# A change to a kernel

A Trainium2 kernel in Tile. Each change is traced through the code before it is run; then its result is given, and at the end why.

## The inputs

From the reference program:

~~~python
D_MODEL = 1024
BATCH = 1
SEQ = 256
DEPTH = 2
N_MIXERS = 2
N_POOL_GROUPS = 4
POOL_GROUP = D_MODEL // N_POOL_GROUPS
POOL_WINDOWS = (2, 4, 8, 16)
N_HEADS = 16
QK_NOPE = 64
QK_ROPE = 32
V_HEAD = 64
Q_LORA = D_MODEL // 4
KV_LORA = D_MODEL // 8
ROPE_THETA = 10000.0
D_FF = 11 * D_MODEL // 4
Q_BLOCK = 128
EPS = 1e-6
N_MOD = 9
N_POOL_LAYERS = (DEPTH + 1) // 2
N_MLA_LAYERS = DEPTH // 2
ATTN_SCALE = (QK_NOPE + QK_ROPE) ** -0.5
kernel_name = "hybrid_pool_mla_macaron_encoder"
_drawn_inputs = setup_inputs
def setup_inputs(seed: int = 0) -> dict:
    key = jax.random.key(seed)
    ks = jax.random.split(key, 20)
    n = jax.random.normal
    f32 = jnp.float32
    return {
        "x": n(ks[0], (BATCH, SEQ, D_MODEL), f32),
        "c": n(ks[1], (BATCH, D_MODEL), f32),
        "ada_w": n(ks[2], (DEPTH, D_MODEL, N_MOD * D_MODEL), f32) * (0.5 * D_MODEL ** -0.5),
        "ada_b": n(ks[3], (DEPTH, N_MOD * D_MODEL), f32) * 0.01,
        "norm_g": 1.0 + 0.05 * n(ks[4], (DEPTH, 6, D_MODEL), f32),
        "ffn_w_in": n(ks[5], (DEPTH, 2, D_MODEL, 2 * D_FF), f32) * D_MODEL ** -0.5,
        "ffn_w_out": n(ks[6], (DEPTH, 2, D_FF, D_MODEL), f32) * D_FF ** -0.5,
        "pool_w": n(ks[7], (N_POOL_LAYERS, N_POOL_GROUPS, POOL_GROUP, POOL_GROUP), f32) * POOL_GROUP ** -0.5,
        "pool_b": n(ks[8], (N_POOL_LAYERS, N_POOL_GROUPS, POOL_GROUP), f32) * 0.01,
        "pool_scale": 1.0 + 0.05 * n(ks[9], (N_POOL_LAYERS, D_MODEL), f32),
        "mla_w_in": n(ks[10], (N_MLA_LAYERS, D_MODEL, Q_LORA + KV_LORA + QK_ROPE), f32) * D_MODEL ** -0.5,
        "mla_q_norm": 1.0 + 0.05 * n(ks[11], (N_MLA_LAYERS, Q_LORA), f32),
        "mla_kv_norm": 1.0 + 0.05 * n(ks[12], (N_MLA_LAYERS, KV_LORA), f32),
        "mla_w_uq": n(ks[13], (N_MLA_LAYERS, Q_LORA, N_HEADS, QK_NOPE + QK_ROPE), f32) * Q_LORA ** -0.5,
        "mla_w_uk": n(ks[14], (N_MLA_LAYERS, KV_LORA, N_HEADS, QK_NOPE), f32) * KV_LORA ** -0.5,
        "mla_w_uv": n(ks[15], (N_MLA_LAYERS, KV_LORA, N_HEADS, V_HEAD), f32) * KV_LORA ** -0.5,
        "mla_w_o": n(ks[16], (N_MLA_LAYERS, N_HEADS * V_HEAD, D_MODEL), f32) * (N_HEADS * V_HEAD) ** -0.5,
    }
def setup_inputs(seed=0):
    import zlib
    import numpy as np
    out = dict(_drawn_inputs(seed))
    spreads = {}
    factors = {'pool_b': 4.215, 'mla_q_norm': 5.6}
    for name, (base, spread) in spreads.items():
        noise = np.random.default_rng([zlib.crc32(name.encode()), seed]).standard_normal(out[name].shape)
        drawn = base * np.exp(spread * noise) if base else spread * noise
        out[name] = __import__('jax').numpy.asarray(drawn.astype(out[name].dtype))
    for name, factor in factors.items():
        out[name] = (out[name] * factor).astype(out[name].dtype)
    return out
~~~

## The kernel

This version passes the check below. Parts that the changes do not touch are left out, as marked.

~~~python
import math
from contextlib import ExitStack
import numpy as np
import concourse.bass as bass
import concourse.tile as tile
from concourse import mybir
from concourse.masks import make_identity
from concourse._compat import with_exitstack
F32 = mybir.dt.float32
F32R = mybir.dt.float32r
AF = mybir.ActivationFunctionType
ALU = mybir.AluOpType
AX = mybir.AxisListType
P = 128
D = 1024
S = 256
NT = S // P
KD = D // P
# ... lines 19 to 56 left out
):
    nc = tc.nc
    PSUM = bass.MemoryType.PSUM
    cpool = ctx.enter_context(tc.tile_pool(name="const", bufs=1))
    hlp = ctx.enter_context(tc.tile_pool(name="hl", bufs=N_HL))
    rawp = ctx.enter_context(tc.tile_pool(name="raw", bufs=N_RAW))
    rowp = ctx.enter_context(tc.tile_pool(name="row", bufs=2))
    smallp = ctx.enter_context(tc.tile_pool(name="small", bufs=2))
    statp = ctx.enter_context(tc.tile_pool(name="stat", bufs=4))
    psum = ctx.enter_context(tc.tile_pool(name="psum", bufs=2, space=PSUM))
# ... lines 67 to 69 left out
        return rawp.tile([P, 2048], F32, tag="raw", name=name)
    def tr_tile(name):
        return psum.tile([P, 512], F32, tag="tr", name=name)
    def acc_tile(t, name):
        return [psum.tile([P, 512], F32, tag=f"acc{t}{hf}", name=f"{name}_{hf}", bufs=1) for hf in range(2)]
# ... lines 75 to 79 left out
    def mm3(ps, lh, ll, rh, rl, first, last):
        nc.tensor.matmul(ps, lhsT=lh, rhs=rh, start=first, stop=False)
        nc.tensor.matmul(ps, lhsT=lh, rhs=rl, start=False, stop=False)
        nc.tensor.matmul(ps, lhsT=ll, rhs=rh, start=False, stop=last)
# ... lines 84 to 123 left out
    class Bulk:
        def __init__(self):
# ... lines 126 to 130 left out
            self.after = []
        def add(self, key, load, high, low):
            self.tasks.append((key, load, high, low))
        def index(self, key):
            return next((i for i, t in enumerate(self.tasks) if t[0] == key), -1)
# ... lines 136 to 154 left out
        def high(self, key):
            i = self.index(key)
            self.advance()
            assert i < self.loaded
            self.high_to(i)
# ... lines 160 to 166 left out
        def low_part(self, key, a, b, last):
            assert self.tasks[self.done][0] == key
            self.tasks[self.done][3](a, b)
            if last:
                self.done += 1
                self.advance()
        def until(self, key):
            i = self.index(key)
            while self.done <= i:
                self.step()
# ... lines 177 to 180 left out
        def finish_pe(self, n=99):
            self.after += [f() for f in self.fin[:n]]
            self.fin = self.fin[n:]
        def finish(self, n=99):
            self.finish_pe(n)
            for f in self.after:
                f()
            self.after = []
    bulk = Bulk()
    def split_work(name, st, put, width=2048):
        def high(lo_=0, hi_=width):
            if lo_ == 0:
                st.append(hl_tile(f"{name}H"))
            nc.scalar.copy(st[1][:, lo_:hi_], st[0][:, lo_:hi_])
# ... lines 195 to 201 left out
        return high, low
    mods = {}
    held = {}
    def ada_vector(layer, m, finish, hold=None, prefetch=None):
        st = {}
        wv = ada_w[layer].rearrange("(p k) n -> p k n", k=KD)
        def load(q):
            def go():
                if q == 1 and prefetch is not None:
                    prefetch()
                raw = raw_tile(f"ada{layer}{m}{q}")
                nc.sync.dma_start(
                    raw.rearrange("p (k n) -> p k n", k=2), wv[:, 2 * q : 2 * q + 2, m * D : (m + 1) * D]
                )
                st[q] = raw
            return go
        def compute(q):
            def go():
                rv = st.pop(q).rearrange("p (k n) -> p k n", k=2)
                if q == 0:
                    st["acc"] = rowp.tile([P, D], F32, tag="acc", name=f"aacc{layer}{m}", bufs=3)
                acc = st["acc"]
                for j in range(2):
                    ada_step(acc, rv[:, j, :], 2 * q + j)
                if q == 3:
# ... lines 227 to 233 stand in the diff
        st = {}
        wv = ada_w[layer].rearrange("(p k) n -> p k n", k=KD)
        c0 = m * D + hf * 512
        def load(q):
            def go():
                raw = raw_tile(f"adah{m}{hf}{q}")
                nc.sync.dma_start(
                    raw.rearrange("p (k n) -> p k n", k=4), wv[:, 4 * q : 4 * q + 4, c0 : c0 + 512]
                )
                st[q] = raw
            return go
        def compute(q):
            def go():
                rv = st.pop(q).rearrange("p (k n) -> p k n", k=4)
                if m not in accs:
                    accs[m] = rowp.tile([P, D], F32, tag="acc", name=f"aacc{layer}{m}", bufs=3)
                acc = accs[m][:, hf * 512 : (hf + 1) * 512]
                for j in range(4):
                    ada_step(acc, rv[:, j, :], 4 * q + j)
                if q == 1:
                    bulk.fin.append(lambda: finish_cols(layer, m, range(hf * 4, hf * 4 + 4))(acc))
            return go
        return [(("adah", m, hf, q), load(q), None, compute(q)) for q in range(2)]
    def ada_step(acc, w, k):
        if k == 0:
            nc.vector.tensor_scalar(acc, w, sc[:, 0:1], None, op0=ALU.mult)
        else:
            nc.vector.scalar_tensor_tensor(acc, w, sc[:, k : k + 1], acc, op0=ALU.mult, op1=ALU.add)
    def finish_cols(layer, m, js=range(KD)):
        def go(acc):
            ps = tr_tile(f"ps_mod{layer}{m}")
            j0, n = js[0], len(js)
            for j in js:
                nc.tensor.matmul(
                    ps[:, j : j + 1],
                    lhsT=acc[:, (j - j0) * P : (j - j0 + 1) * P],
                    rhs=ones[:, 0:1],
                    start=True,
                    stop=True,
                )
            if (layer, m) not in mods:
                mods[layer, m] = cpool.tile([P, KD], F32, name=f"mod{layer}{m}")
            col = mods[layer, m][:, j0 : j0 + n]
            b = C_B + layer * 72 + m * KD + j0
            def after():
                nc.vector.tensor_add(col, ps[:, j0 : j0 + n], cols[:, b : b + n])
                if m % 3 == 1:
                    g = (layer * 6 + 2 * (m // 3)) * KD + j0
# ... lines 282 to 291 stand in the diff
        def prefetch():
            for hf in range(2):
                for ap in (
                    ada_b[layer : layer + 1, m * D + hf * 512 : m * D + (hf + 1) * 512],
                    norm_g[layer, 2 * sub + 1 : 2 * sub + 2, hf * 512 : (hf + 1) * 512],
                ):
                    r = rowp.tile([P, 512], F32, tag="bc", name="bc", bufs=4)
                    nc.sync.dma_start(r, ap.to_broadcast([P, 512]))
                    rows.append(r)
        def finish(acc, banks=None):
            dst = rowp.tile([P, D], F32, tag="G", name=f"G{layer}{sub}", bufs=1)
            mods[layer, m] = dst
            pss = banks or [tr_tile(f"ps_row{layer}{m}{hf}") for hf in range(2)]
            for hf in range(2):
                nc.tensor.matmul(pss[hf], lhsT=ones, rhs=acc[:, hf * 512 : (hf + 1) * 512], start=True, stop=True)
            def after(halves=(0, 1)):
                for hf in halves:
                    sl = slice(hf * 512, (hf + 1) * 512)
                    nc.vector.tensor_add(dst[:, sl], pss[hf], rows[2 * hf])
                    nc.vector.scalar_tensor_tensor(
                        dst[:, sl], dst[:, sl], 1.0, rows[2 * hf + 1], op0=ALU.add, op1=ALU.mult
                    )
            return after
        return ada_vector(layer, m, finish, hold, prefetch)
    def rstd(ss, k):
        ms = statp.tile([P, 1], F32, tag="ms", name="ms")
        nc.vector.scalar_tensor_tensor(ms, ss[:, 0:1], float(k * EPS), ss[:, 1:2], op0=ALU.add, op1=ALU.add)
        r = statp.tile([P, 1], F32, tag="r", name="r")
        nc.gpsimd.tensor_tensor(r, ms, mhalf, op=ALU.pow)
        return r
    def sumsq_half(ss, src, hf, scale):
        junk = rowp.tile([P, 512], mybir.dt.bfloat16, tag="junk", name="junk", bufs=1)
        nc.scalar.activation(
            junk, src, AF.Square, scale=scale, accum_out=ss[:, hf : hf + 1]
        )
    def post_norm(t, y, weight):
        ss = statp.tile([P, 2], F32, tag="ss", name="ss")
        for hf in range(2):
            sumsq_half(ss, y[hf], hf, (1.0 / 32.0) / weight)
        return rstd(ss, 1.0 / (weight * weight))
    def post_add(t, y, r, G, last=False):
        tmp = rowp.tile([P, D], F32, tag="xr", name=f"tmp{t}")
        s2 = None if last else statp.tile([P, 2], F32, tag="ss", name="s2")
        for hf in range(2):
            sl = slice(hf * 512, (hf + 1) * 512)
            nc.vector.scalar_tensor_tensor(tmp[:, sl], y[hf], r, G[:, sl], op0=ALU.mult, op1=ALU.mult)
            nc.vector.tensor_add(xt[t][:, sl], xt[t][:, sl], tmp[:, sl])
            if last:
                nc.sync.dma_start(out[0, t * P : (t + 1) * P, sl], xt[t][:, sl])
            else:
                sumsq_half(s2, xt[t][:, sl], hf, 1.0 / 32.0)
        return s2
# ... lines 344 to 350 stand in the diff
        return xr
    def turn_half(t, hf, xr):
        ps = tr_tile(f"ps_h{t}{hf}")
        for j in range(4):
            kk = hf * 4 + j
            nc.tensor.transpose(ps[:, j * P : (j + 1) * P], xr[:, kk * P : (kk + 1) * P], ident)
        return ps
    def mod_half(t, hf, ps, hT, layer, sub, on_act):
        A, B = mods[layer, 3 * sub + 1], mods[layer, 3 * sub]
        hh, hl = hT
        pv = ps.rearrange("p (j q) -> p j q", j=4)
        h = rowp.tile([P, 512], F32, tag="hs", name=f"hs{t}{hf}", bufs=4)
        hv = h.rearrange("p (j q) -> p j q", j=4)
        bsl = slice(hf * 4, hf * 4 + 4)
        if on_act:
            for j in range(4):
                kk = hf * 4 + j
                nc.scalar.activation(
                    hv[:, j, :], pv[:, j, :], AF.Identity, bias=B[:, kk : kk + 1], scale=A[:, kk : kk + 1]
                )
        else:
            nc.vector.tensor_mul(hv, pv, A[:, bsl].unsqueeze(2).to_broadcast([P, 4, P]))
            nc.vector.tensor_add(hv, hv, B[:, bsl].unsqueeze(2).to_broadcast([P, 4, P]))
        def high():
            if on_act:
                nc.vector.tensor_copy(hh[:, bsl, :], hv)
            else:
                nc.scalar.copy(hh[:, bsl, :], hv)
        def low():
            nc.vector.tensor_sub(hl[:, bsl, :], hv, hh[:, bsl, :].bitcast(F32))
        return high, low, h
    def new_hT(t):
        return hT_tile(t, "H", f"hTH{t}"), hT_tile(t, "L", f"hTL{t}")
    def pre(t, xr, layer, sub):
        hT = new_hT(t)
        h0, l0, _ = mod_half(t, 0, turn_half(t, 0, xr), hT, layer, sub, True)
        h1, l1, _ = mod_half(t, 1, turn_half(t, 1, xr), hT, layer, sub, False)
# ... lines 388 to 392 left out
    class FFN:
        def __init__(self, layer, fi):
            self.layer, self.fi = layer, fi
            self.wi, self.wo = {}, {}
            self.acc = {}
# ... lines 398 to 428 left out
        def plan(self, ada, first_chunk=0, extra_out=None):
            ada = list(ada)
            slots = list(range(max(1, first_chunk - 1), NCH - 1))
            per = {c: len(ada) * (i + 1) // len(slots) - len(ada) * i // len(slots) for i, c in enumerate(slots)}
            seq = []
            take = lambda n: [ada.pop(0) for _ in range(min(n, len(ada)))]
            if extra_out is not None:
                seq += [self.task_out(extra_out)]
            for c in range(first_chunk, NCH):
                if c == 2:
                    seq += [self.task_out(1)]
                seq += [self.task_in(c, 0), self.task_in(c, 1)]
                n = per.get(c - 1, 0)
                seq += take(n // 2)
                if c > 0 and c != 2:
                    seq += [self.task_out(c - 1)]
                seq += take(n - n // 2)
            seq += take(len(ada)) + [self.task_out(NCH - 1)]
            for t in seq:
                bulk.add(*t)
        def need_in(self, c, q):
            bulk.until(("wi", self.layer, self.fi, c, q))
        def high_in(self, c, q):
            bulk.high(("wi", self.layer, self.fi, c, q))
        def high_out(self, c):
            bulk.high(("wo", self.layer, self.fi, c))
        def need_out(self, c):
            bulk.until(("wo", self.layer, self.fi, c))
        def mm_in(self, ps, c, t, hT, ks):
            hh, hl = hT
            for k in ks:
                wh, wl = self.wi[c, k // 4]
                mm3(ps, hh[:, k, :], hl[:, k, :], wh[:, k % 4, :], wl[:, k % 4, :], k == 0, k == KD - 1)
# ... lines 462 to 467 left out
        def inn(self, c, t, hT):
            ps = psum.tile([P, 512], F32, tag="in", name=f"in{c}{t}")
# ... lines 470 to 474 left out
            for a in range(2):
                nc.tensor.transpose(ps[:, a * P : (a + 1) * P], g[:, a * P : (a + 1) * P], ident)
            gh = smallp.tile([P, 2, P], F32R, tag="gH", name=f"gH{c}{t}", bufs=3)
            gl = smallp.tile([P, 2, P], F32R, tag="gL", name=f"gL{c}{t}", bufs=3)
            split(gh, gl, ps[:, 0 : 2 * P].rearrange("p (a q) -> p a q", a=2))
            self.st[c, t] = (gh, gl)
        def outt(self, c, t):
            if t not in self.acc:
                self.acc[t] = acc_tile(t, f"acc{t}")
            acc = self.acc[t]
            gh, gl = self.st.pop((c, t))
            wh, wl = self.wo[c]
            parts = [
                (lhs, rhs, a, hf, c == 0 and a == 0 and i == 0, c == NCH - 1 and a == 1 and i == 2)
                for a in range(2)
                for i, (lhs, rhs) in enumerate(((gh, wh), (gh, wl), (gl, wh)))
                for hf in range(2)
            ]
            if c == NCH - 1:
                parts.sort(key=lambda p: p[3])
            for lhs, rhs, a, hf, f, l in parts:
# ... lines 496 to 502 stand in the diff
            self.need_in(1, 0)
            next(c1)
            self.need_in(1, 1)
            self.high_out(0)
            self.act(ps, 0, 0)
            next(c1)
            self.need_out(0)
# ... lines 510 to 516 stand in the diff
            ps = self.inn(0, 1, hT1)
            self.need_out(1)
            self.act(ps, 0, 1)
            self.outt(1, 0)
            ps = self.inn(1, 1, hT1)
            self.need_in(2, 1)
            self.tr(0, 1)
            self.act(ps, 1, 1)
            self.outt(0, 1)
            self.pend_tr, self.pend_out = [(1, 1)], []
            return hT1
        def head_first(self, hT, h0, halves):
            pss = {}
            for c in range(3):
                if c > 0:
                    a = acc_tile(c - 1, f"first{c}")
                for t in range(NT):
                    pss[c, t] = psum.tile([P, 512], F32, tag="in", name=f"in0{t}") if c == 0 else a[t]
                    for k in range(4):
                        nc.tensor.matmul(
                            pss[c, t], lhsT=h0[t][:, k * P : (k + 1) * P], rhs=self.wi[c, 0][:, k, :],
# ... lines 538 to 540 left out
            def rest(c, t):
                if c == 0:
                    hh, hl = hT[t]
                    wh, wl = self.wi[0, 1]
                    for lh, w in ((hh, wh), (hl, wh), (hh, wl)):
                        for k in range(4, KD):
                            nc.tensor.matmul(
                                pss[c, t], lhsT=lh[:, k, :], rhs=w[:, k % 4, :], start=False,
                                stop=lh is hh and w is wl and k == KD - 1,
                            )
                else:
                    self.mm_in(pss[c, t], c, t, hT[t], range(4, KD))
# ... lines 553 to 555 left out
            self.act(pss[0, 0], 0, 0)
            rest(0, 1)
            self.act(pss[0, 1], 0, 1)
# ... lines 559 to 561 left out
            self.act(pss[1, 0], 1, 0)
# ... lines 563 to 565 left out
            self.act(pss[1, 1], 1, 1)
            rest(2, 0)
            self.tr(1, 0)
            self.act(pss[2, 0], 2, 0)
# ... lines 570 to 573 left out
            self.act(pss[2, 1], 2, 1)
# ... lines 575 to 581 left out
        def unit(self, c, t, hT):
# ... lines 583 to 592 left out
            self.pend_out.append(self.pend_tr.pop(0))
            self.pend_tr.append((c, t))
            if len(self.pend_out) > 1:
                self.outt(*self.pend_out.pop(0))
            bulk.finish(summed)
# ... lines 598 to 601 left out
        def tail(self, hT, post0, pre0, after, next_weights, nxt=None):
# ... lines 603 to 606 left out
            while len(self.pend_out) > 1:
                self.outt(*self.pend_out.pop(0))
# ... lines 609 to 612 left out
            bulk.finish()
            self.outt(c9, 0)
            self.outt(c10, 0)
            next_weights()
            self.tr(c9, 1)
            ps = self.inn(c10, 1, hT[1])
            s2 = post0(self.acc[0])
            self.act(ps, c10, 1)
            if nxt is not None:
                bulk.high_part(nxt, 0, 1024)
            self.outt(c9, 1)
            xr = after(s2)
            self.tr(c10, 1)
            if nxt is not None:
                bulk.high_part(nxt, 1024, 2048)
            res = pre0(xr)
# ... lines 629 to 649 left out
    def pool_map(t, hT):
# ... lines 651 to 654 left out
        for hf in range(2):
            ps = psum.tile([P, 512], F32, tag="in", name=f"z{t}{hf}")
            for g in range(2):
                for a in range(2):
                    k = hf * 4 + g * 2 + a
                    mm3(
# ... lines 661 to 663 left out
            sl = slice(hf * 512, (hf + 1) * 512)
            copies.append((z[:, sl], ps))
        return copies
    def pool_bias(t):
        acc = acc_tile(t, f"accp{t}")
        for hf in range(2):
            nc.tensor.matmul(
                acc[hf],
# ... lines 672 to 676 left out
        return acc
    def pool_mix(acc, t, tt):
        for g in range(NG):
            nc.tensor.matmul(
                acc[g // 2][:, (g % 2) * GW : (g % 2 + 1) * GW],
# ... lines 682 to 686 left out
    def pool_scale_rows(t, acc):
# ... lines 688 to 690 left out
        for hf in range(2):
            sl = slice(hf * 512, (hf + 1) * 512)
            nc.vector.tensor_mul(y[:, sl], acc[hf], pool_st["bs"][:, D + hf * 512 : D + (hf + 1) * 512])
        return [y[:, 0:512], y[:, 512:1024]]
    mla = {}
    def mla_tasks():
        wv = mla_w_in.rearrange("(k p) n -> p k n", p=P)
        n_in = 4 * WIN_COLS
        def add(key, fill, width, put):
            st = []
            def load():
                raw = raw_tile(key)
                fill(raw)
                st.append(raw)
            bulk.add((key,), load, *split_work(key, st, put, width))
        for q in range(2):
            add(
# ... lines 708 to 712 left out
                lambda h, lo, q=q: mla.__setitem__(
# ... lines 714 to 723 left out
        add("mukv", fill_ukv, 2048, lambda h, lo: mla.__setitem__("ukv", (h, lo)))
        for q in range(2):
            add(
# ... lines 727 to 729 left out
                lambda h, lo, q=q: mla.__setitem__(("uq", q), (h, lo)),
            )
        wov = mla_w_o.rearrange("(j p) d -> p j d", p=P)
        for q in range(4):
            add(
# ... lines 735 to 739 left out
                lambda h, lo, q=q: mla.__setitem__(
# ... lines 741 to 743 left out
    def mla_consts():
        tabs = rowp.tile([P, D], F32, tag="acc", name="tabs", bufs=3)
        mla["qtab"] = tabs[:, 0 : 2 * S].rearrange("p (a n) -> p a n", a=2)
        mla["ktab"] = tabs[:, 2 * S : 2 * S + NT * 64].rearrange("p (a n) -> p a n", a=NT)
        nc.sync.dma_start(mla["qtab"], qtab)
        nc.sync.dma_start(mla["ktab"], ktab)
    def mla_latents(t, hT):
        hh, hl = hT
        ps = psum.tile([P, 512], F32, tag="in", name=f"lat{t}")
        for k in range(KD):
            wh, wl = mla["win", k // 4]
            mm3(ps[:, :WIN_COLS], hh[:, k, :], hl[:, k, :], wh[:, k % 4, :], wl[:, k % 4, :], k == 0, k == KD - 1)
        return ps
    def mla_latents_sq(t, ps):
# ... lines 758 to 763 left out
        nc.vector.tensor_mul(kr, ps[:, QL + KVL : WIN_COLS], mla["ktab"][:, t, :])
# ... lines 765 to 779 left out
    def mla_latT(t, cn):
        if "latT" not in mla:
            mla["latT"] = hl_tile("latT")
        lt = mla["latT"]
        ts = slice(t * P, (t + 1) * P)
        cqh = lt[:, 0:512].rearrange("p (k q) -> p k q", k=2)
        cql = lt[:, 512:1024].rearrange("p (k q) -> p k q", k=2)
        ckh, ckl = lt[:, 1024:1280], lt[:, 1280:1536]
        krh, krl = lt[:, 1536:1792], lt[:, 1792:2048]
        pt = tr_tile(f"ps_lat{t}")
        for j in (2, 3, 0, 1):
            nc.tensor.transpose(pt[:, j * P : (j + 1) * P], cn[:, j * P : (j + 1) * P], ident)
        cs = rowp.tile([P, 512], F32, tag="hs", name=f"cs{t}", bufs=4)
        nc.vector.tensor_mul(
            cs[:, : 3 * P].rearrange("p (j q) -> p j q", j=3),
            pt[:, : 3 * P].rearrange("p (j q) -> p j q", j=3),
            cols[:, C_Q : C_Q + 3].unsqueeze(2).to_broadcast([P, 3, P]),
        )
        split(ckh[:, ts], ckl[:, ts], cs[:, 2 * P : 3 * P])
        split(krh[:, ts], krl[:, ts], pt[:, 3 * P :])
        split(cqh[:, :, ts], cql[:, :, ts], cs[:, : 2 * P].rearrange("p (k q) -> p k q", k=2))
        mla.update(cq=(cqh, cql), ck=(ckh, ckl), kr=(krh, krl))
    def mla_values(t):
        ckh, ckl = mla["ck"]
# ... lines 804 to 814 stand in the diff
                nc.vector.tensor_copy(v[:, sl], ps)
        mla["v", t] = v
    def preload(func):
        t = statp.tile([P, 1], F32, tag="preload", name="preload")
        nc.scalar.activation(t, mhalf, func)
    def mla_heads(during):
        cqh, cql = mla["cq"]
        ckh, ckl = mla["ck"]
        uh, ul = mla["ukv"]
        kt = hl_tile("kT").rearrange("p (s h x n) -> p s h x n", s=2, h=2, x=2)
        for s in range(2):
            for x, kr_x in enumerate(mla["kr"]):
                nc.vector.tensor_copy(kt[64:128, s, 0, x, :], kr_x[64:128, :].bitcast(F32))
                nc.scalar.copy(kt[0:64, s, 1, x, :], kr_x[0:64, :].bitcast(F32))
        oTh = hl_tile("oTH").rearrange("p (j q) -> p j q", j=KD)
        oTl = hl_tile("oTL").rearrange("p (j q) -> p j q", j=KD)
        mla["o"] = (oTh, oTl)
        accA, accB = acc_tile(0, "att0"), acc_tile(1, "att1")
        st = {}
        LATE = HEADS - 3
        def pe_k(h):
            pr = h // 2
            ps = tr_tile(f"ps_k{pr}")
            wsl = slice(pr * P, (pr + 1) * P)
            mm3(ps[:, :S], uh[:, wsl], ul[:, wsl], ckh, ckl, True, True)
            st["k", pr] = ps
        def k_high(h):
            pr, s = h // 2, (h // 2) % 2
            for o in range(2):
                b = slice(o * 64, o * 64 + 64)
                nc.scalar.copy(kt[b, s, o, 0, :], st["k", pr][b, :S])
        def k_low(h):
            pr, s = h // 2, (h // 2) % 2
            ps = st.pop(("k", pr))
            for o in range(2):
                b = slice(o * 64, o * 64 + 64)
                nc.vector.tensor_sub(kt[b, s, o, 1, :], ps[b, :S], kt[b, s, o, 0, :].bitcast(F32))
        def pe_q(h):
            ps = tr_tile(f"ps_q{h}")
            wsl = slice(h * P, (h + 1) * P)
            for k in range(2):
                wh, wl = mla["uq", k]
                mm3(ps[:, :S], wh[:, wsl], wl[:, wsl], cqh[:, k, :], cql[:, k, :], k == 0, k == 1)
            st["q", h] = ps
        def q_mod(h):
            qm = smallp.tile([P, S], F32, tag="g", name=f"qm{h}")
            nc.vector.tensor_mul(qm, st["q", h][:, :S], mla["qtab"][:, h % 2, :])
# ... lines 862 to 866 left out
        def q_low(h):
            ql = smallp.tile([P, S], F32R, tag="gL", name=f"ql{h}", bufs=3)
            nc.vector.tensor_sub(ql, st["q", h], st["qh", h].bitcast(F32))
            st["q", h] = (st.pop(("qh", h)), ql)
        def pe_s(h):
            s = (h // 2) % 2
            qh, ql = st.pop(("q", h))
            ps = psum.tile([P, 512], F32, tag="in", name=f"s{h}")
            for t in range(NT):
                ts = slice(t * P, (t + 1) * P)
                mm3(
                    ps[:, t * S : (t + 1) * S], qh[:, ts], ql[:, ts], kt[:, s, h % 2, 0, :], kt[:, s, h % 2, 1, :],
# ... lines 879 to 885 left out
        def s_exp(h):
            ps, nm = st.pop(("s", h)), st.pop(("nm", h))
            p = rowp.tile([P, 512], F32, tag="bc", name=f"p{h}", bufs=4)
            sm = statp.tile([P, 2], F32, tag="sm", name=f"sm{h}")
            for t in range(NT):
                nc.scalar.activation(
                    p[:, t * S : (t + 1) * S], ps[:, t * S : (t + 1) * S], AF.Exp, bias=nm[:, t : t + 1],
# ... lines 893 to 902 left out
        def pe_pt(h):
            p = st.pop(("p", h))
# ... lines 905 to 910 left out
                    )
            st["pt", h] = ps
        def pt_copy(h):
            pT = rowp.tile([P, 2, S], F32, tag="xr", name=f"pT{h}")
            nc.scalar.copy(pT, st.pop(("pt", h)).rearrange("p (k q) -> p k q", k=2))
            st["pT", h] = pT
        def pe_pv(h):
            pT = st.pop(("pT", h))
            pr = h // 2
            ps = accB[h % 2][:, 0:S] if h < LATE else psum.tile([P, 512], F32, tag="in", name=f"pv{h}")[:, 0:S]
            for kk in range(2):
                nc.tensor.matmul(
                    ps, lhsT=mla["v", kk][:, pr * P : (pr + 1) * P], rhs=pT[:, kk, :], start=kk == 0, stop=kk == 1
                )
            st["o", h] = ps
        def o_high(h):
            b = slice((h % 2) * 64, (h % 2) * 64 + 64)
            nc.scalar.copy(oTh[b, h // 2, :], st["o", h][b, :])
        def o_low(h):
            b = slice((h % 2) * 64, (h % 2) * 64 + 64)
            nc.vector.tensor_sub(oTl[b, h // 2, :], st.pop(("o", h))[b, :], oTh[b, h // 2, :].bitcast(F32))
# ... lines 932 to 938 stand in the diff
            on(i, 0, even(pe_k))
            on(i, 0, pe_q)
            on(i, 6, o_high)
            on(i, 5, pt_copy)
            on(i, 0, even(k_high))
            on(i, 1, q_low)
            on(i, 2, s_max)
            on(i, 2, s_exp)
            on(i, 3, p_norm)
            on(i, 0, even(k_low))
            on(i, 0, q_mod)
            on(i, 0, q_high)
            on(i, 4, pe_pt)
            on(i, 5, pe_pv)
            on(i, 6, o_low)
            during(i)
    def mla_out(t, acc, js):
        oTh, oTl = mla["o"]
        ts = slice(t * P, (t + 1) * P)
        for j in js:
            wh, wl = mla["wo", j // 2]
# ... lines 960 to 963 left out
            ):
                for hf in range(2):
                    nc.tensor.matmul(
                        acc[hf],
                        lhsT=lhs[:, j, ts],
                        rhs=rhs[:, j % 2, hf * 512 : (hf + 1) * 512],
                        start=f,
                        stop=l,
                    )
    f0, f2, f3, f5 = FFN(0, 0), FFN(0, 1), FFN(1, 0), FFN(1, 1)
    nop = lambda *a: None
    accs = {}
    first = ada_half(0, 0, 0, accs) + ada_half(0, 1, 0, accs)
    with_load = lambda t, f: (t[0], lambda: (t[1](), f()), *t[2:])
    first[2] = with_load(first[2], lambda: load_x(0))
    first[3] = with_load(first[3], lambda: load_x(1))
    h01, h11 = ada_half(0, 0, 1, accs), ada_half(0, 1, 1, accs)
    w0 = [f0.task_in_whole(c, 0) for c in range(3)]
    first += [w0[0], h01[0], w0[1], h01[1], w0[2], *h11]
    ss1 = shift_scale(0, 1)
    first += [f0.task_in(0, 1), ss1[0], f0.task_in(1, 1), ss1[1], f0.task_in(2, 1), f0.task_out(0)]
# ... lines 985 to 994 stand in the diff
        s2 = statp.tile([P, 2], F32, tag="ss", name="s2")
        for hf in range(2):
            sumsq_half(s2, xt[t][:, hf * 512 : (hf + 1) * 512], hf, 1.0 / 32.0)
        return s2
    def chain1_of(y, weight, G, layer, sub):
        def gen():
            r = post_norm(1, y, weight)
            yield
            s2 = post_add(1, y, r, G)
            yield
            xr = pre_xr(1, s2)
# ... lines 1006 to 1013 stand in the diff
        G = lambda: mods[layer, 3 * sub + 2]
        return f.tail(
            hT,
            lambda acc: post(0, acc, 0.5, G()),
            lambda xr: pre(0, xr, nlayer, nsub),
            lambda s2: pre_xr(0, s2),
            next_weights,
            nxt,
        )
    bulk.until(("adah", 0, 0, 1))
    turn_g()
    turn_b()
    bulk.finish_pe()
    bulk.until(("adah", 1, 0, 0))
    s20 = first_rstd(0)
    xr0 = pre_xr(0, s20)
    bulk.until(("adah", 1, 0, 1))
    s21 = first_rstd(1)
    xr1 = pre_xr(1, s21)
    hT = [new_hT(0), new_hT(1)]
    turned = [turn_half(0, 0, xr0)]
    bulk.finish()
    turned += [turn_half(1, 0, xr1)]
    parts = [mod_half(t, 0, ps, hT[t], 0, 0, t == 1) for t, ps in enumerate(turned)]
    def first_halves():
        bulk.until(("adah", 0, 1, 0))
        yield
        for high, low, _ in parts:
            high()
# ... lines 1043 to 1045 left out
        bulk.until(("adah", 0, 1, 1))
        bulk.finish_pe()
        yield
        bulk.until(("adah", 1, 1, 1))
        f0.high_in(0, 1)
        for f in bulk.after:
            f()
        bulk.after = []
        late = [turn_half(0, 1, xr0)]
        bulk.finish()
        late += [turn_half(1, 1, xr1)]
        late = [mod_half(t, 1, ps, hT[t], 0, 0, t == 0) for t, ps in enumerate(late)]
        for high, _, _ in late:
            high()
# ... lines 1060 to 1063 left out
    f0.head_first(hT, [p[2] for p in parts], first_halves())
    turn_late = load_columns_late()
    f0.unit(3, 0, hT[0])
    f0.unit(3, 1, hT[1])
    turn_late()
    f0.body(4, hT)
    def to_pool():
        bulk.until(("pw",))
    hT0 = ffn_tail(f0, hT, 0, 0, 0, 1, to_pool)
    pool_consts()
    acc1 = f0.acc[1]
    z0 = pool_map(0, hT0)
    r = post_norm(1, acc1, 0.5)
    for dst, src in z0:
        nc.scalar.copy(dst, src)
    s2 = post_add(1, acc1, r, mods[0, 2])
    rows_of_gate = held["pool"]([psum.tile([P, 512], F32, tag="in", name=f"ps_row{hf}") for hf in range(2)])
    rows_of_gate([0])
    accp0 = pool_bias(0)
    pool_mix(accp0, 0, 0)
    xr = pre_xr(1, s2)
    rows_of_gate([1])
    hT1 = pre(1, xr, 0, 1)
    accp1 = pool_bias(1)
    (dst0, src0), (dst1, src1) = pool_map(1, hT1)
    f2.need_in(0, 0)
    f2.high_in(0, 1)
    nc.scalar.copy(dst0, src0)
    nc.scalar.copy(dst1, src1)
    f2.need_in(0, 1)
# ... lines 1094 to 1101 stand in the diff
    y1 = pool_scale_rows(1, accp1)
    def next_f3():
        f3.need_in(0, 1)
    hT0 = ffn(f2, hT0, chain1_of(y1, 1.0, mods[0, 5], 0, 2), 0, 2, 1, 0, next_f3, ("wi", 1, 0, 1, 0))
# ... lines 1106 to 1140 stand in the diff
        elif i in (HEADS, HEADS + 1):
            a = (i - HEADS) * 1024
            bulk.high_part(("mwo1",), a, a + 1024)
            bulk.low_part(("mwo1",), a, a + 1024, a > 0)
        elif i == HEADS + 2:
            preload(AF.Silu)
            bulk.until(("mwo2",))
        elif i == HEADS + 3:
            out_acc[0] = acc_tile(0, "accm0")
            mla_out(0, out_acc[0], range(0, 4))
            bulk.until(("mwo3",))
        elif i == HEADS + 5:
            mla_out(0, out_acc[0], range(4, 7))
    mla_heads(during)
    acc0 = out_acc[0]
    mla_out(0, acc0, range(7, 8))
    f5.need_in(0, 0)
    r = post_norm(0, acc0, 1.0)
    s2 = post_add(0, acc0, r, mods[1, 5])
    acc1 = acc_tile(1, "accm1")
    mla_out(1, acc1, range(0, 6))
    f5.high_in(0, 1)
    xr = pre_xr(0, s2)
    hT0 = pre(0, xr, 1, 2)
    f5.need_in(0, 1)
    mla_out(1, acc1, range(6, 8))
    hT1 = f5.head(hT0, chain1_of(acc1, 1.0, mods[1, 5], 1, 2))
    f5.body(2, [hT0, hT1])
    f5.tail([hT0, hT1], lambda acc: post(0, acc, 0.5, mods[1, 8], True), nop, nop, nop)
    post(1, f5.acc[1], 0.5, mods[1, 8], True)
def _shape_constants():
# ... lines 1172 to 1174 left out
    for g, w in enumerate((2, 4, 8, 16)):
# ... lines 1176 to 1227 left out
~~~

## The check

Each version is built for the chip and then run in the instruction-level simulator with its race detector on. The run must end, and the outputs must be finite and agree with the reference within bounds. A version can fail by a data race, a semaphore race, a deadlock, NaN or inf, wrong values, a read of memory that it has not written, or a refusal by the build. The simulator fills memory that was never written with NaN and refuses most reads of bytes that still belong to an earlier tile. Tile gives a tile its slot at its first write; tiles of one tag take their slots in the order in which the code first writes them, while other ready work may be reordered; a deadlock over slots is found when the kernel is built.

## Change 1, to the kernel above

~~~diff
--- before.py
+++ after.py
@@ -227,7 +227,7 @@
                     if hold is None:
                         bulk.fin.append(lambda: finish(acc))
                     else:
-                        held[hold] = lambda banks: finish(acc, banks)
+                        held[hold] = lambda *banks: finish(acc, *banks)
             return go
         return [(("ada", layer, m, q), load(q), None, compute(q)) for q in range(4)]
     def ada_half(layer, m, hf, accs):
@@ -282,10 +282,12 @@
                     nc.vector.scalar_tensor_tensor(col, col, 1.0, cols[:, g : g + n], op0=ALU.add, op1=ALU.mult)
             return after
         return go
-    def shift_scale(layer, sub):
-        return ada_vector(layer, 3 * sub, finish_cols(layer, 3 * sub)) + ada_vector(
-            layer, 3 * sub + 1, finish_cols(layer, 3 * sub + 1)
-        )
+    def shift_scale(layer, sub, hold=()):
+        pieces = []
+        for i in range(2):
+            m = 3 * sub + i
+            pieces += ada_vector(layer, m, finish_cols(layer, m), hold[i] if hold else None)
+        return pieces
     def gate(layer, sub, hold=None):
         m = 3 * sub + 2
         rows = []
@@ -344,7 +346,8 @@
     def post(t, y, weight, G, last=False):
         return post_add(t, y, post_norm(t, y, weight), G, last)
     def pre_xr(t, s2):
-        r = rstd(s2, 1.0)
+        return pre_scale(t, rstd(s2, 1.0))
+    def pre_scale(t, r):
         xr = rowp.tile([P, D], F32, tag="xr", name=f"xr{t}")
         nc.scalar.activation(xr[:, 0:512], xt[t][:, 0:512], AF.Copy, scale=r)
         nc.vector.tensor_scalar(xr[:, 512:1024], xt[t][:, 512:1024], r, None, op0=ALU.mult)
@@ -496,7 +499,7 @@
                 nc.tensor.matmul(
                     acc[hf], lhsT=lhs[:, a, :], rhs=rhs[:, a, hf * 512 : (hf + 1) * 512], start=f, stop=l
                 )
-        def head(self, hT0, chain1):
+        def head(self, hT0, chain1, fill=lambda: (lambda: None)):
             c1 = chain1()
             self.need_in(0, 1)
             ps = self.inn(0, 0, hT0)
@@ -510,7 +513,9 @@
             next(c1)
             ps = self.inn(1, 0, hT0)
             self.tr(0, 0)
+            after = fill()
             hT1 = next(c1)
+            after()
             self.act(ps, 1, 0)
             self.outt(0, 0)
             self.tr(1, 0)
@@ -804,11 +809,12 @@
         uh, ul = mla["ukv"]
         ts = slice(t * P, (t + 1) * P)
         v = rowp.tile([P, D], F32, tag=f"hTH{t}", name=f"v{t}", bufs=1)
+        pss = acc_tile(1, f"v{t}")
         for hf in range(2):
+            wsl = slice(1024 + hf * 512, 1024 + (hf + 1) * 512)
+            mm3(pss[hf], ckh[:, ts], ckl[:, ts], uh[:, wsl], ul[:, wsl], True, True)
+        for hf, ps in enumerate(pss):
             sl = slice(hf * 512, (hf + 1) * 512)
-            wsl = slice(1024 + hf * 512, 1024 + (hf + 1) * 512)
-            ps = psum.tile([P, 512], F32, tag="in", name=f"v{t}{hf}")
-            mm3(ps, ckh[:, ts], ckl[:, ts], uh[:, wsl], ul[:, wsl], True, True)
             if hf == 0:
                 nc.scalar.copy(v[:, sl], ps)
             else:
@@ -932,7 +938,6 @@
         def on(i, lag, f):
             if 0 <= i - lag < HEADS:
                 f(i - lag)
-        preload(AF.Exp)
         even = lambda f: (lambda h: f(h) if h % 2 == 0 else None)
         for i in range(HEADS + 7):
             on(i, 2, pe_s)
@@ -985,10 +990,10 @@
     first += [ss1[2], f0.task_out(1), ss1[3], f0.task_in(3, 0), f0.task_in(3, 1)]
     for t_ in first:
         bulk.add(*t_)
-    f0.plan(ss1[4:] + gate(0, 0) + shift_scale(0, 2) + gate(0, 1, hold="pool"), first_chunk=4, extra_out=2)
+    f0.plan(ss1[4:] + gate(0, 0) + shift_scale(0, 2, ("sh2", "sc2")) + gate(0, 1, hold="pool"), first_chunk=4, extra_out=2)
     pool_task()
-    f2.plan(gate(0, 2) + shift_scale(1, 0) + shift_scale(1, 1))
-    f3.plan(gate(1, 0) + shift_scale(1, 2) + gate(1, 1, hold="mla"))
+    f2.plan(gate(0, 2) + shift_scale(1, 0) + shift_scale(1, 1, ("sh4", "sc4")))
+    f3.plan(gate(1, 0) + shift_scale(1, 2, ("sh5", "sc5")) + gate(1, 1, hold="mla"))
     mla_tasks()
     f5.plan(gate(1, 2))
     def first_rstd(t):
@@ -1006,8 +1011,14 @@
             yield
             yield pre(1, xr, layer, sub)
         return gen
-    def ffn(f, hT0, chain1, layer, sub, nlayer, nsub, next_weights, nxt=None):
-        hT1 = f.head(hT0, chain1)
+    def reduce_held(*names):
+        afters = [held[n]() for n in names]
+        def after():
+            for f in afters:
+                f()
+        return after
+    def ffn(f, hT0, chain1, layer, sub, nlayer, nsub, next_weights, nxt=None, **kw):
+        hT1 = f.head(hT0, chain1, **kw)
         f.body(2, [hT0, hT1])
         return ffn_tail(f, [hT0, hT1], layer, sub, nlayer, nsub, next_weights, nxt)
     def ffn_tail(f, hT, layer, sub, nlayer, nsub, next_weights, nxt=None):
@@ -1094,8 +1105,10 @@
     pool_mix(accp1, 1, 0)
     pool_mix(accp0, 0, 1)
     pool_mix(accp1, 1, 1)
+    after = reduce_held("sh2", "sc2")
     y0 = pool_scale_rows(0, accp0)
     r = post_norm(0, y0, 1.0)
+    after()
     s2 = post_add(0, y0, r, mods[0, 5])
     xr = pre_xr(0, s2)
     hT0 = pre(0, xr, 0, 2)
@@ -1106,35 +1119,42 @@
     def next_mla():
         bulk.until(("mwi1",))
         mla_consts()
-    hT0 = ffn(f3, hT0, chain1_of(f2.acc[1], 0.5, mods[0, 8], 1, 0), 1, 0, 1, 1, next_mla)
+    hT0 = ffn(f3, hT0, chain1_of(f2.acc[1], 0.5, mods[0, 8], 1, 0), 1, 0, 1, 1, next_mla, fill=lambda: reduce_held("sh4", "sc4"))
     acc1 = f3.acc[1]
     lat0 = mla_latents(0, hT0)
     r = post_norm(1, acc1, 0.5)
     bulk.high(("mukv",))
     s2 = post_add(1, acc1, r, mods[1, 2])
     rows_of_gate = held["mla"](acc_tile(0, "gate_rows"))
+    bulk.low_part(("mukv",), 0, 1024, False)
+    r = rstd(s2, 1.0)
     ss0, cn0 = mla_latents_sq(0, lat0)
-    xr = pre_xr(1, s2)
+    xr = pre_scale(1, r)
     scale0 = mla_latents_norm(0, lat0, ss0, cn0)
+    bulk.low_part(("mukv",), 1024, 2048, True)
     scale0()
     hT1 = pre(1, xr, 1, 1)
+    bulk.high(("muq0",))
     mla_latT(0, cn0)
-    bulk.until(("mukv",))
     bulk.high(("muq1",))
+    preload(AF.Exp)
+    bulk.until(("muq0",))
     lat1 = mla_latents(1, hT1)
-    mla_values(0)
-    bulk.until(("muq0",))
     ss1, cn1 = mla_latents_sq(1, lat1)
     scale1 = mla_latents_norm(1, lat1, ss1, cn1)
-    rows_of_gate([0])
+    after = reduce_held("sh5", "sc5")
+    mla_values(0)
     scale1()
+    bulk.until(("muq1",))
     mla_latT(1, cn1)
-    bulk.until(("muq1",))
-    rows_of_gate([1])
-    mla_values(1)
+    after()
     out_acc = {}
     def during(i):
-        if 4 <= i < 8:
+        if i < 2:
+            rows_of_gate([i])
+            if i == 1:
+                mla_values(1)
+        elif 4 <= i < 8:
             a = (i - 4) * 512
             bulk.high_part(("mwo0",), a, a + 512)
             bulk.low_part(("mwo0",), a, a + 512, i == 7)
~~~

### Trace

1. The diff, in order.
   - `held[hold]` takes `*banks`. `shift_scale` gains `hold`, so its `acc` tiles (tag "acc", 3 bufs) may stay unreduced.
   - `pre_xr` is split into `rstd` and `pre_scale`.
   - `head` gains `fill`, called before the last `next(c1)`, with its `after()` following it.
   - `mla_values` moves its PSUM from tag "in" to acc10/acc11.
   - `preload(AF.Exp)` moves earlier.
   - Plans hold sh2/sc2, sh4/sc4 and sh5/sc5. `reduce_held` runs two `finish_cols`, each with a "tr" tile (2 bufs).
   - The MLA section is reordered: `low_part` for mukv, an earlier muq0, and `rows_of_gate` and `mla_values(1)` moved into `during`.

2. Arguments. `held[n]()` calls `finish(acc)`, and `finish_cols`' `go(acc)` takes exactly that. `held["pool"]([..])` and `held["mla"](acc_tile(..))` pass one list, which becomes `banks`. `acc` is a local of each `go` call, so each closure holds its own tile. `ss1` is still a list of eight tasks. These calls fit.

3. Who writes each `mods` entry before its first read?
   - sh2/sc2 are m=6,7 of layer 0. `after()` comes before `pre(0, xr, 0, 2)`.
   - sh4/sc4 are m=3,4 of layer 1. They are written in f3's head, and first read by `pre(0, xr, 1, 1)` in f3's tail.
   - sh5/sc5 are m=6,7 of layer 1. They are written before `mla_heads`, and first read by `pre(0, xr, 1, 2)` after it.
   
   The `held` keys exist by then. f0's tasks precede "pw", f2's precede f3's wi tasks, and f3's precede "mwi1". In each `after`, the scale column gets its add and then its `scalar_tensor_tensor`, as it did before. All reads have writers.

4. Tag "acc", 3 slots. During f0, sh2, sc2 and pool are held, so all 3 slots are full. The next acc first write is gate(0,2) in f2's plan. Its `slots` start at 1, so that task follows wi chunk 2, after both `held["pool"]` and `reduce_held("sh2","sc2")`. In f2, sh4 and sc4 take two slots. f3's first ada task also comes with chunk 2, and `need_in(2, 1)` in `head` is after `fill`. Both cases close.

5. At the end of f3, sh5, sc5 and mla fill all three slots, and `mla_consts()` then writes `tabs`, the fourth tile of the tag, by DMA. Does anything that frees a slot need `tabs`? The first release is by the matmuls of `held["mla"](acc_tile(0, "gate_rows"))`. They read `acc` and `ones`, and write acc00/acc01. Those banks were last read by f3's `post0` in the tail. PE work ahead of them is the tail and `mla_latents(0)`, whose weights were loaded by `bulk.until(("mwi1",))`, written before the `tabs` DMA. Even if mukv's load queues on sync behind `tabs`, the gate matmuls do not read mukv. The first read of `ktab`, in `mla_latents_sq(0, lat0)`, is written after `held["mla"]`. `tabs` therefore waits and then gets mla's slot: late, but no cycle.

6. Tag "tr", 2 slots, at `fill`. `reduce_held("sh4","sc4")` fills both banks. Next in code is `pre(1, ...)`, whose `turn_half(1, 0, xr)` needs a "tr" slot, and only after it comes `after()`, whose adds free the banks. Is this a cycle? The adds read ps_mod and `cols`, and write fresh `mods[1,3]`, `mods[1,4]` tiles. `pre(1, xr, 1, 0)` reads `mods[1,0]` and `mods[1,1]`. The adds need nothing from `pre`, and they first-write no "tr" tile. The VectorE instructions of `pre` that precede them wait for `turn_half` and are not ready. The adds are ready and may be scheduled ahead, so the banks free. It would be a cycle only if VectorE kept code order. Tile orders ready work, so this closes on that property.

7. The same shape occurs at sh5/sc5. Both "tr" slots are taken, then `mla_latT(1, cn1)` wants `pt`, and `after()` is last. The adds do not touch `cn1`, `pt` or `latT`. It closes in the same way. In the pool section, `after()` precedes `pre`, so nothing waits there.

8. `mla_values` on acc10/acc11, 1 buf. v0 is written after lat1. The previous tile is f3.acc[1], last read in `post_add(1, acc1, ...)`, which is earlier. v1 is written in `during(1)`, although `accB = acc_tile(1, "att1")` was called before it. Is the order of tiles wrong? A slot goes at first write: v0, then v1 at i=1, then att1 at i=5 in `pe_pv(0)`. v1's readers are two copies that do not need att1. Each of the two banks takes one matmul group of `mm3(..., True, True)` over 512 fp32, one full 2 KiB bank. The SBUF tiles `v0`, `v1` reuse hTH0 and hTH1, whose last readers `mla_latents(0)` and `(1)` come earlier. `pe_pv(0)` reads v1 at i=5, after its write at i=1.

9. `rows_of_gate([i])` in `during`. Trip i=0 handles half 0, i=1 handles half 1, and no later trip repeats it. acc00 stays held until i=0, acc01 until i=1. The printed heads code uses accB at i=5. The uses of accA are in left-out lines, but any write of it waits for a release that needs no data from the heads. The four "bc" rows are freed by i=1, and `p0` is first written at i=2. G's previous content, `mods[1,2]`, was last read in `post_add(1, acc1, r, mods[1, 2])` before. `mods[1,5]` is first read after the heads.

10. Bulk order. After `until(("mwi1",))`, the old code already ran high mukv and then mukv. `low_part(("mukv",), 0, 1024, False)` asserts `tasks[done]` is mukv; the first call leaves `done`, the second advances it. The low function already accepts part ranges for "mwo0"; its body is left out. High muq0 asserts less than the old high muq1 at the same `done`. `ukv` is complete before `mla_values(0)`.

11. The hl tiles. muq0's low part now precedes lat1, so six new tiles (mukv two, muq0H, latT, muq1H, muq0L) stand beside the four of `win`, where five stood before. N_HL is left out. If a slot is short, muq0L waits for lat1, and lat1 needs hT1 and `win`, not muq0L. By the heads the set is the same as before. No cycle follows.

12. `pre_scale(1, r)`. `r` and `ms` are among 4 bufs, and `mla_latents_sq` falls between production and use without overwriting, since a live tile keeps its slot. The early `preload(AF.Exp)` reads `mhalf`, written long before. The Trainium skill says a table load precedes any activation that needs one, so moving it changes time only.

13. Weighing. No fault is found in values or reads. The riskiest new accesses are the "tr" tiles wanted before `after()` in code order, closed by the adds being independent and ready, and `tabs` behind three held accs, closed by the gate matmuls not needing it. What remains is the chance that the builder's slot order makes a cycle. The forecast is a pass, with a deadlock as the alternative.

Verdict before the run: it passes the check (chance of passing: 80 in 100).

### Result

The version deadlocked.

~~~text
DeadlockException: Deadlock detected!
Tile ps_h10_3571 (needed by I-3572, InstMatmult from kernel.py::359) is waiting for a slot of tag 'tr' of pool 'psum' (bufs=2); all of that tag's slots are held by ps_mod13_3549, ps_mod14_3559.
Tile wi30_3650 (needed by I-3651, InstDMACopy from kernel.py::406) is waiting for a slot of tag 'raw' of pool 'raw' (bufs=4); all of that tag's slots are held by ada120_3508, wi20_3471, wi21_3487, wo1_3322.
If the tiles on a line above must be live at the same time, raise bufs= for their tag or give some of them another tag.
  line 1244, in kernel: with _tile.TileContext(nc) as tc, tc.manual_schedule():
~~~

## Trying a fix

The transpose in `turn_half`, I-3572 at 359, cannot give ps_h10_3571 one of the 2 'tr' slots, because ps_mod13_3549 and ps_mod14_3559 hold both. `after = fill()` filled them, and only the adds in `after()` read them. Those adds are written behind `next(c1)`, whose `pre` puts VectorE work that waits for that transpose in front of them. Under `tc.manual_schedule()` the order is not rearranged, so step 6 rests on a freedom that is absent. wi30_3650, waiting for 'raw', is a consequence. The change set this off by placing `after()` after `next(c1)`. The sh5/sc5 pair repeats it: `mla_latT(1, cn1)` wants `pt` before its `after()`. Each pair's adds must precede the next 'tr' tile. A third 'tr' buffer would cost PSUM, whose eight banks the 'tr', 'in' and four acc tags already fill.

~~~diff
--- before.py
+++ after.py
@@ -515,6 +515,6 @@
             self.tr(0, 0)
             after = fill()
+            after()
             hT1 = next(c1)
-            after()
             self.act(ps, 1, 0)
             self.outt(0, 0)
@@ -1147,6 +1147,6 @@
     scale1()
     bulk.until(("muq1",))
+    after()
     mla_latT(1, cn1)
-    after()
     out_acc = {}
     def during(i):
~~~

The adds need only the reduction matmuls and constant columns, and now stand ahead of the work that waits for the next 'tr' tile, so both 'tr' slots can free for `turn_half` or `mla_latT`. No tile or byte is added. The remaining risk is a later fault the first hid: `tabs` behind three held 'acc' tiles, or the 'hl' slots for the earlier muq0. The gate matmuls free an 'acc' slot without `tabs`, and ten 'hl' tiles are fewer than the twelve live in the heads. Left-out tags remain unseen. Chance of passing: 82 in 100.

The patched version passed the check.

The run confirms that both first-try moves together build and pass in the simulator; the patched version was not run on a chip. The patch cures the fault for the check. It gives up placing the adds after `pre` and `mla_latT`, somewhat more order than needed: "must precede" is too strong, since one freed slot would serve. Only the first move answers a shown message. That `tc.manual_schedule()` fixes the order, and the `hl` total, rest partly on lines left out.

## Why change 1 failed

An add that frees a slot can be independent in data and still stand behind VectorE work that waits for that slot. The message and the pass after the move bear out that the builder did not lift the adds over `pre`; that `tc.manual_schedule()` is the reason is inferred. Before the change, these reductions went through `bulk.fin`, and `bulk.finish()` called `finish_pe` and then ran the adds, with no `pre` between.

On a chip. The build stops while the instructions are being ordered, so no program exists and nothing reaches a chip.

The trace in hindsight. Step 6 went wrong. It found the exact cycle and even stated the condition: "It would be a cycle only if VectorE kept code order". It then closed on "Tile orders ready work", assuming without a test that the scheduler would lift the adds over `pre`'s VectorE instructions. "The adds need nothing from `pre`" holds for data only, not for place on the engine.

The printed order `after = fill()`, `hT1 = next(c1)`, `after()`, against "tr" with `bufs=2`, showed that the release depended wholly on that reordering.

Step 7 repeats the error for `reduce_held("sh5", "sc5")`, where `mla_latT(1, cn1)` wants `pt` before `after()`. The build stopped at the earlier place, so no message shows this one. The patched version mends both, and no run tests the second move alone. Step 7's closing of the pool section stands. Step 13 named deadlock as the alternative but rested the pass on the same assumption.

To carry over. When a change opens tiles early and defers the instructions that release them, count the tag's slots and look for any tile of that tag first written between the two. If every slot is held and the releasing instruction stands behind work on its own engine that waits, directly or through other engines, for that tile, under a manual schedule treat it as a deadlock even when it is independent in data.
